# A change to a kernel

A Trainium2 kernel in Tile for eight cores. Each change is traced through the code before it is run; then its result is given, and at the end why.

## The inputs

From the reference program:

~~~python
D_MODEL = 1024
BATCH = 1
SEQ = 1024
DEPTH = 1
HEAD_DIM = 64
POOL_WINDOWS = (2, 4, 8, 16)
POOL_GROUP_DIM = D_MODEL // 16
POOL_DIM = len(POOL_WINDOWS) * POOL_GROUP_DIM
ATTN_GROUPS = ((128, 1), (512, 4), (2048, 16))
N_ATTN_HEADS = (D_MODEL - POOL_DIM) // HEAD_DIM
HEADS_PER_GROUP = N_ATTN_HEADS // len(ATTN_GROUPS)
ATTN_DIM = N_ATTN_HEADS * HEAD_DIM
D_MIX = POOL_DIM + ATTN_DIM
D_IN = POOL_DIM + 3 * ATTN_DIM
D_FF = 64 * int(math.ceil(8 * D_MODEL / (3 * 64)))
RMS_EPS = 1e-6
kernel_name = "hymba_pool_dilated_alibi_macaron"
_drawn_inputs = setup_float32
def setup_float32(seed: int = 0) -> dict:
    key = jax.random.key(0)
    ks = jax.random.split(key, 20)
    f32 = jnp.float32
    def nrm(k, shape, fan_in):
        return jax.random.normal(k, shape, f32) * (fan_in ** -0.5)
    def gain(k, n):
        return 1.0 + 0.02 * jax.random.normal(k, (DEPTH, n), f32)
    return {
        "x": jax.random.normal(ks[0], (BATCH, SEQ, D_MODEL), f32),
        "g_ffn1_pre": gain(ks[1], D_MODEL),
        "w1_gate": nrm(ks[2], (DEPTH, D_MODEL, D_FF), D_MODEL),
        "w1_up": nrm(ks[3], (DEPTH, D_MODEL, D_FF), D_MODEL),
        "w1_down": nrm(ks[4], (DEPTH, D_FF, D_MODEL), D_FF),
        "g_ffn1_post": gain(ks[5], D_MODEL),
        "g_mix_pre": gain(ks[6], D_MODEL),
        "w_in": nrm(ks[7], (DEPTH, D_MODEL, D_IN), D_MODEL),
        "w_pool_lin": nrm(ks[8], (DEPTH, len(POOL_WINDOWS), POOL_GROUP_DIM, POOL_GROUP_DIM), POOL_GROUP_DIM),
        "pool_scale": gain(ks[9], POOL_DIM),
        "w_out": nrm(ks[10], (DEPTH, D_MIX, D_MODEL), D_MIX),
        "g_mix_post": gain(ks[11], D_MODEL),
        "g_ffn2_pre": gain(ks[12], D_MODEL),
        "w2_gate": nrm(ks[13], (DEPTH, D_MODEL, D_FF), D_MODEL),
        "w2_up": nrm(ks[14], (DEPTH, D_MODEL, D_FF), D_MODEL),
        "w2_down": nrm(ks[15], (DEPTH, D_FF, D_MODEL), D_FF),
        "g_ffn2_post": gain(ks[16], D_MODEL),
    }
def setup_float32(seed=0):
    import zlib
    import numpy as np
    out = dict(_drawn_inputs(seed))
    spreads = {}
    factors = {'g_ffn1_pre': 3.802,
     'g_ffn1_post': 5.631,
     'g_mix_pre': 3.698,
     'pool_scale': 12.003,
     'g_mix_post': 11.96,
     'g_ffn2_pre': 20.5,
     'g_ffn2_post': 36.563}
    for name, (base, spread) in spreads.items():
        noise = np.random.default_rng([zlib.crc32(name.encode()), seed]).standard_normal(out[name].shape)
        drawn = base * np.exp(spread * noise) if base else spread * noise
        out[name] = __import__('jax').numpy.asarray(drawn.astype(out[name].dtype))
    for name, factor in factors.items():
        out[name] = (out[name] * factor).astype(out[name].dtype)
    return out
def setup_inputs():
    return {k: jnp.asarray(v).astype(jnp.bfloat16) for k, v in setup_float32(0).items()}
~~~

## The kernel

This version passes the check below.

~~~python
import numpy as np
import ml_dtypes
from concourse import mybir
import concourse.bass as bass
from concourse.replica_groups import get_cc_xor_peer_info, get_hbm_peer
BF = mybir.dt.bfloat16
F32 = mybir.dt.float32
ALU = mybir.AluOpType
ACT = mybir.ActivationFunctionType
GROUPS = [list(range(8))]
FF = 1376
PIECES = [(0, 256), (256, 640), (640, 1024), (1024, 1376)]
FCH = [(i * 128, min(FF, i * 128 + 128)) for i in range(11)]
NEG = -1e30
WARM0 = 14
FZ = 304
def input_shard_spec():
    return {
        "x": (None, ("core_a", "core_b"), None),
        "w1_gate": (None, None, "hbm"),
        "w1_up": (None, None, "hbm"),
        "w1_down": (None, "hbm", None),
        "w2_gate": (None, None, "hbm"),
        "w2_up": (None, None, "hbm"),
        "w2_down": (None, "hbm", None),
        "w_pool_lin": (None, "core_a", None, None),
        "pool_scale": (None, "core_a"),
    }
def seg0(b):
    return min(max(2 * b - 1, 0), 12)
def rank_tables():
    bias = np.full((8, 128, 2, 2, 768), NEG, np.float32)
    pool = np.zeros((8, 128, 2, 2, 256), np.float32)
    slopes = [2.0 ** (-8.0 * (i + 1) / 12) for i in range(12)]
    p = np.arange(128)
    for r in range(8):
        jj, sg = r // 4, r % 4
        for jp in range(2):
            j = 2 * jj + jp
            w = 2 ** (j + 1)
            for h in range(2):
                iq = 128 * h + p
                t = 4 * iq + sg
                b = 4 * h + p // 32
                m0 = np.array([seg0(x) for x in b])
                tk = 64 * m0[:, None] + np.arange(256)[None, :]
                d = np.abs(tk - t[:, None])
                bias[r, :, h, jp, 0:256] = np.where(d <= 64, -slopes[j] * d * 8, NEG)
                ik = np.arange(256)[None, :]
                d = np.abs(ik - iq[:, None])
                bias[r, :, h, jp, 256:512] = np.where(d <= 64, -slopes[4 + j] * 4 * d * 8, NEG)
                bias[r, :, h, jp, 512:768] = np.where(d % 4 == 0, -slopes[8 + j] * 4 * d * 8, NEG)
            for i in range(256):
                t = 4 * i + sg
                b = i // 32
                lo = min(max(t - w // 2, 0), 1024)
                hi = min(max(t - w // 2 + w, 0), 1024)
                m0 = seg0(b)
                for tk in range(lo, hi):
                    kk = tk - 64 * m0
                    pool[r, kk % 128, jp, kk // 128, i] += 1.0 / (hi - lo)
                kk = t - 64 * m0
                pool[r, kk % 128, jp, kk // 128, i] -= 1.0
    tab = np.concatenate([bias.reshape(8, 128, 3072), pool.reshape(8, 128, 1024)], axis=2)
    return tab.reshape(1024, 4096).astype(ml_dtypes.bfloat16)
def kernel(tc, ins, outs):
    nc = tc.nc
    out = outs[0][0]
    tab = nc.inline_tensor(rank_tables(), "rank_tab")
    idt = nc.inline_tensor(np.eye(128, dtype=ml_dtypes.bfloat16), "ident")
    sel_np = np.concatenate([np.tile(np.eye(t), (128 // t, 128 // t)) for t in (64, 32)], axis=1)
    selt = nc.inline_tensor(sel_np.astype(np.float32), "sel_tab")
    V, S, PE, GP = nc.vector, nc.scalar, nc.tensor, nc.gpsimd
    with (
        tc.sbuf_pool(name="wp", bufs=1) as wp,
        tc.sbuf_pool(name="cp", bufs=1) as cp,
        tc.sbuf_pool(name="ap", bufs=2) as ap,
        tc.manual_schedule(),
    ):
        psums = [tc.psum_pool(name="mm", bufs=5), tc.psum_pool(name="aux", bufs=2), tc.psum_pool(name="st", bufs=1)]
        mmp, auxp, stp = [q.__enter__() for q in psums]
        x_in = ins["x"][0]
        xs = cp.tile([128, 2, 1024], BF, name="xs", tag="A")
        apar = nc.scalar.partition_id() % 2
        nc.scalar.dma_start(out=xs[:, 0, :], in_=x_in[bass.ds(apar * 128, 128), :])
        nc.scalar.dma_start(out=xs[:, 1, :], in_=x_in[bass.ds(128 - apar * 128, 128), :])
        S.preload_act_table_set("natural_log_exp_and_others")
        ones = cp.tile([128, 512], BF, name="ones")
        V.memset(ones[:], 1.0)
        eps = cp.tile([128, 1], F32, name="eps")
        V.memset(eps[:], 1e-6)
        wl = cp.tile([128, 128], BF, name="wl")
        V.memset(wl[:], 0.0)
        g0b = cp.tile([128, 1024], BF, name="g0b", tag="act")
        ident = cp.tile([128, 128], BF, name="ident")
        nc.sync.dma_start(out=ident[:], in_=idt[:, :])
        nc.sync.dma_start(out=g0b[:], in_=ins["g_ffn1_pre"][0:1, :].to_broadcast([128, 1024]))
        pid = nc.sync.partition_id()
        def warm(dst, n, k):
            for _ in range(k):
                PE.matmul(dst, ones[:, 0:128], ones[:, 0:n], start=True, stop=True)
        wt = auxp.tile([128, 512], F32, name="wt", tag="aux")
        warm(wt[:], 512, WARM0)
        tick = cp.tile([1, 64], BF, name="tick")
        ticks = [0]
        hist = []
        def load(dst, src, lag=None):
            if lag and len(hist) % 2 == 0:
                pace(hist[-lag])
            nc.sync.dma_start(out=dst, in_=src)
            hist.append(dst[0:1, 0, 0:1] if len(dst.shape) == 3 else dst[0:1, 0:1])
        def pace(ap_):
            n = ticks[0]
            ticks[0] += 1
            nc.sync.dma_start(out=tick[0:1, n : n + 1], in_=ap_)
        last = {}
        gall = cp.tile([33, 128], BF, name="gall")
        def load_gu(pre, n, lst, lag=None, hold=None):
            a, b = PIECES[n]
            for key in ("gate", "up"):
                flat = wp.tile([128, 8 * (b - a) + (32 if n == 3 else 0)], BF, name=f"{pre}{key}{n}", tag=f"{key}{n}")
                t = flat[:, 0 : 8 * (b - a)].rearrange("p (c f) -> p c f", c=8)
                if pre == "w2" and n == 3:
                    GP.memset(flat[:, 8 * (b - a) :], 0.0)
                    last[key] = flat
                src = ins[f"{pre}_{key}"][0].rearrange("(c p) f -> p c f", p=128)
                for c0 in (0, 4):
                    d, v = t[:, c0 : c0 + 4, :], src[:, c0 : c0 + 4, a:b]
                    if hold is not None and key == "up":
                        hold.append((d, v, lag))
                    else:
                        load(d, v, lag)
                lst[key].append(t)
        def load_down(pre, lst, lag=None):
            for f, (a, b) in enumerate(FCH):
                t = wp.tile([128, 1024], BF, name=f"{pre}down{f}", tag=f"down{f}")
                lst["down"].append(t)
                load(t[0 : b - a, :], ins[f"{pre}_down"][0][a:b, :], lag)
        w1 = {"gate": [], "up": [], "down": []}
        w2 = {"gate": [], "up": [], "down": []}
        for n in range(4):
            load_gu("w1", n, w1)
            if n == 1:
                for q, k in enumerate(["g_ffn1_post", "g_mix_pre", "g_mix_post", "g_ffn2_pre"]):
                    nc.sync.dma_start(out=gall[8 * q : 8 * q + 8, :], in_=ins[k][0].rearrange("(c p) -> c p", p=128))
                nc.sync.dma_start(out=gall[32:33, :], in_=ins["pool_scale"][:, :])
        load_down("w1", w1)
        wz = []
        for n in range(5):
            t = wp.tile([128, 8, 512], BF, name=f"wz{n}", tag=f"wz{n}")
            wz.append(t)
            src = ins["w_in"][0].rearrange("(c p) f -> p c f", p=128)
            lag = 4 if n >= 2 else None
            if n < 4:
                for c0 in (0, 2, 4, 6):
                    load(t[:, c0 : c0 + 2, :], src[:, c0 : c0 + 2, 256 + 512 * n : 768 + 512 * n], lag)
            else:
                for c0 in (0, 4):
                    load(t[:, c0 : c0 + 4, 0:256], src[:, c0 : c0 + 4, 2304:2560], lag)
                    load(t[:, c0 : c0 + 4, 256:512], src[:, c0 : c0 + 4, 0:256], lag)
        rt = cp.tile([128, 4096], BF, name="rt")
        for q in range(4):
            load(rt[:, 1024 * q : 1024 * q + 1024], tab[bass.ds(pid * 128, 128), 1024 * q : 1024 * q + 1024], 3)
        for jp in range(2):
            nc.sync.dma_start(out=wl[64 * jp : 64 * jp + 64, 64 * jp : 64 * jp + 64], in_=ins["w_pool_lin"][0, jp])
        wo = []
        def load_wo(a, b):
            for k in range(a, b):
                t = wp.tile([128, 1024], BF, name=f"wo{k}", tag=f"down{k}")
                if k == 4:
                    GP.tensor_copy(t[0:1, 0:2], zrq[0:1, 0, 1, 0:2])
                load(t[:], ins["w_out"][0][128 * k : 128 * k + 128, :], 4)
                wo.append(t)
        load_wo(0, 4)
        sel = cp.tile([128, 2, 128], F32, name="sel")
        nc.sync.dma_start(out=sel[:], in_=selt[:, :].rearrange("p (a b) -> p a b", a=2))
        gt = cp.tile([128, 768], BF, name="gt")
        for T, w0 in ((64, 0), (32, 512)):
            W = 8 * T
            for q in range(128 // T):
                nc.sync.dma_start(out=gt[T * q : T * q + T, w0 : w0 + W], in_=ins["g_ffn2_post"][0:1, W * q : W * q + W].to_broadcast([T, W]))
        p1 = cp.tile([128, 2, 8, 64], BF, name="p1", tag="p")
        r1 = cp.tile([128, 2, 8, 64], BF, name="r1")
        zrq = cp.tile([128, 8, 2, 144], BF, name="zrq")
        zrv = cp.tile([128, 8, 2, 160], BF, name="zrv")
        ms = cp.tile([128, 8, 4, 32], BF, name="ms")
        mr = cp.tile([128, 8, 4, 32], BF, name="mr")
        h2s = cp.tile([128, 2, 8, 64], BF, name="h2s")
        h2r = cp.tile([128, 2, 8, 64], BF, name="h2r")
        def piece_of(f):
            a, b = FCH[f]
            pi = next(i for i, (pa, pb) in enumerate(PIECES) if pa <= a < pb)
            return pi, a - PIECES[pi][0], b - a
        def gate_up256(w, hT, dst):
            def mms(pg, f, es, which=(0, 1)):
                pi, o, m = piece_of(f)
                rhs = hT[:, es, :, :, :].rearrange("p e u c t -> p (e u) c t")
                for k in which:
                    wt_ = (w["gate"], w["up"])[k]
                    lo = 256 * k + 128 * es.start
                    for c in range(8):
                        PE.matmul(pg[0:m, lo : lo + 128 * (es.stop - es.start)], wt_[pi][:, c, o : o + m], rhs[:, :, c, :], start=(c == 0), stop=(c == 7))
            def evac(pg, f):
                m = piece_of(f)[2]
                sg = ap.tile([128, 256], BF, name="sg", bufs=3)
                S.activation(sg[0:m, :], pg[0:m, 0:256], ACT.Silu)
                V.tensor_tensor(dst[0:m, f].rearrange("p a b -> p (a b)"), sg[0:m, :], pg[0:m, 256:512], ALU.mult)
            pgs = [mmp.tile([128, 512], F32, name="pg", tag="mm") for _ in range(2)]
            for k in range(2):
                for f in range(2):
                    mms(pgs[f], f, slice(0, 1), (k,))
            for f in range(2):
                mms(pgs[f], f, slice(1, 2))
                evac(pgs[f], f)
            for f in range(2, 11):
                pg = mmp.tile([128, 512], F32, name="pg", tag="mm")
                mms(pg, f, slice(0, 2))
                evac(pg, f)
        FG = [(0, 4), (4, 8), (8, 10), (10, 11)]
        def gu_mm(w, rhs, grp, mid=None):
            pg = mmp.tile([128, 512], F32, name="pg", tag="mm")
            for n, f in enumerate(range(*grp)):
                if mid and n == 1:
                    mid()
                pi, o, m = piece_of(f)
                for q, key in ((0, "gate"), (1, "up")):
                    lo = 256 * q + 64 * n
                    for c in range(8):
                        lhsT = w[key][pi][:, c, o : o + m] if m == 128 else last[key][:, 352 * c + o : 352 * c + o + 128]
                        PE.matmul(pg[:, lo : lo + 64], lhsT, rhs[:, c, :], start=(c == 0), stop=(c == 7))
            return pg
        def gu_ev(pg, grp, dst, e, u, r=None):
            k = grp[1] - grp[0]
            m = piece_of(grp[0])[2]
            v = pg[0:m, :].rearrange("p (q f t) -> p q f t", q=2, f=4)[:, :, 0:k, :]
            if r is not None:
                t = ap.tile([128, 2, 4, 64], BF, name="gut")
                V.tensor_tensor(t[0:m, :, 0:k], v, r[0:m].unsqueeze(1).unsqueeze(1).to_broadcast([m, 2, k, 64]), ALU.mult)
                v = t[0:m, :, 0:k, :]
            sg = ap.tile([128, 256], BF, name="sg", bufs=3)
            sgv = sg[0:m, :].rearrange("p (f t) -> p f t", f=4)[:, 0:k, :]
            S.activation(sgv, v[:, 0], ACT.Silu)
            V.tensor_tensor(dst[0:m, grp[0] : grp[1], e, 64 * u : 64 * u + 64], sgv, v[:, 1], ALU.mult)
        def down(w, act, e, lo, n, between=None):
            pt = mmp.tile([128, 512], F32, name="pt", tag="mm")
            for c in range(8):
                if between and c in between:
                    between[c]()
                for f, (a, b) in enumerate(FCH):
                    PE.matmul(
                        pt[:, c * n : (c + 1) * n],
                        w["down"][f][0 : b - a, 128 * c : 128 * c + 128],
                        act[0 : b - a, f, e, lo : lo + n],
                        start=(f == 0),
                        stop=(f == 10),
                    )
            return pt[:, 0 : 8 * n].rearrange("p (c t) -> p c t", c=8)
        HV = (slice(0, 4), slice(4, 8))
        def square(y, sq=None, hv=slice(0, 8)):
            if sq is None:
                sq = ap.tile([128, 8, y.shape[2]], BF, name=f"sq{y.shape[2]}", tag="sq")
            S.activation(sq[:, hv], y[:, hv], ACT.Square)
            return sq
        def rstd(sq, tag):
            n = sq.shape[2]
            pst = stp.tile([128, 64], F32, name="pst", tag="st")
            for c in range(8):
                PE.matmul(pst[:, 0:n], ones[:, 0:128], sq[:, c, :], start=(c == 0), stop=(c == 7))
            l = ap.tile([128, n], F32, name=f"lnv{n}", tag="lnv")
            S.activation(l[:], pst[:, 0:n], ACT.Ln, scale=1.0 / 1024, bias=eps[:])
            r = ap.tile([128, n], BF, name=f"rr{n}{tag}", tag="rr" + tag)
            S.activation(r[:], l[:], ACT.Exp, scale=-0.5)
            return r
        def bc(r, k=8):
            return r[:].unsqueeze(1).to_broadcast([128, k, r.shape[1]])
        def gained(y, gain, name):
            n = y.shape[2]
            t = ap.tile([128, 8, n], BF, name=f"{name}{n}", tag=name)
            V.tensor_tensor(t[:], y, gain[:, :, 0:n], ALU.mult)
            return t
        def residual(yg, r, res, dst):
            V.tensor_tensor(yg[:], yg[:], bc(r), ALU.mult)
            V.tensor_tensor(dst, yg[:], res, ALU.add)
        with tc.collective(replica_groups=GROUPS, shared_outs=[r1[:], zrq[:], zrv[:], mr[:], h2r[:]], sems=9) as cc:
            sems = list(cc.sems)
            def pair_send(dst, src):
                sem = sems.pop(0)
                for arm in tc.SwitchCoreId([mybir.EngineType.Pool], n=128):
                    pr = get_hbm_peer(arm.pa)
                    cc.remote_dma(dst, src, remote_sem=sem, pid=pr.peer_pid, routing_id=pr.peer_routing_id, dma_engine_mask=pr.peer_dma_mask)
                cc.wait_inc(sem, 16, acquire=[dst])
            def bcast(dst, src, **kw):
                sem = sems.pop(0)
                inc = cc.remote_dma_broadcast_einops(dst, src, remote_sem=sem, **kw)
                cc.wait_inc(sem, inc, acquire=[dst])
            hT = cp.tile([128, 2, 2, 8, 64], BF, name="hT", tag="C")
            xT = cp.tile([128, 2, 8, 64], BF, name="xT")
            rs = cp.tile([128, 2], F32, name="rs")
            ss = cp.tile([128, 2], F32, name="ss")
            hs = cp.tile([128, 2, 1024], BF, name="hs", tag="B")
            sqs = cp.tile([128, 1024], BF, name="sqs", tag="vtu")
            def transposed(src, dst, cp_):
                tp = auxp.tile([128, 1024], BF, name="tp", tag="aux")
                for c in range(8):
                    PE.transpose(tp[:, 128 * c : 128 * c + 128], src[:, 128 * c : 128 * c + 128], ident[:])
                for u in range(2):
                    cp_(
                        dst(u).rearrange("p c (s i) -> p c s i", s=4),
                        tp[:].rearrange("p (c u i s) -> p u c s i", c=8, u=2, s=4)[:, u],
                    )
            S.activation(sqs[:], xs[:, 0, :], ACT.Square, accum_out=ss[:, 0:1])
            V.tensor_tensor(hs[:, 0, :], xs[:, 0, :], g0b[:], ALU.mult)
            V.tensor_tensor_reduce(hs[:, 1, :], xs[:, 1, :], xs[:, 1, :], 1.0, 0.0, ALU.mult, ALU.add, ss[:, 1:2])
            for e in range(2):
                S.activation(rs[:, e : e + 1], ss[:, e : e + 1], ACT.Ln, scale=1.0 / 1024, bias=eps[:])
                S.activation(rs[:, e : e + 1], rs[:, e : e + 1], ACT.Exp, scale=-0.5)
            V.tensor_scalar(hs[:, 0, :], hs[:, 0, :], rs[:, 0:1], None, ALU.mult)
            V.tensor_tensor(hs[:, 1, :], xs[:, 1, :], g0b[:], ALU.mult)
            V.tensor_scalar(hs[:, 1, :], hs[:, 1, :], rs[:, 1:2], None, ALU.mult)
            for e in range(2):
                transposed(hs[:, e, :], lambda u: hT[:, e, u], (S.copy, V.tensor_copy)[e])
            S.preload_act_table_set("silu_and_others")
            act1 = cp.tile([128, 11, 2, 128], BF, name="act1", tag="act")
            gate_up256(w1, hT, act1)
            S.preload_act_table_set("natural_log_exp_and_others")
            gs = cp.tile([128, 33], F32, name="gs")
            gp = auxp.tile([128, 1024], BF, name="gp", tag="aux")
            PE.transpose(gp[:, 0:33], gall[0:33, :], ident[0:33, 0:33])
            V.tensor_copy(gs[:], gp[:, 0:33])
            G = [None]
            for n in range(4):
                t = cp.tile([128, 8, 64], BF, name=f"G{n}")
                (V if n < 2 else GP).tensor_scalar(t[:], gs[:, 8 * n : 8 * n + 8].unsqueeze(2).to_broadcast([128, 8, 64]), 0.5 if n == 0 else 1.0, None, ALU.mult)
                G.append(t)
            transposed(xs[:, 0, :], lambda u: xT[:, u], V.tensor_copy)
            def send_partner(w, act, u, ps, rs_):
                pt = down(w, act, 1, 64 * u, 64)
                S.copy(ps[:, u], pt)
                pair_send(rs_[:, u], ps[:, u])
            def own_sum(w, act, lo, n, rs_, between=None):
                pt = down(w, act, 0, lo, n, between)
                y = ap.tile([128, 8, n], BF, name=f"y{n}", tag="y")
                sq = None
                o = lo % 64
                for hv in HV:
                    V.tensor_tensor(y[:, hv], pt[:, hv], rs_[:, lo // 64, hv, o : o + n], ALU.add)
                    sq = square(y, sq, hv)
                return y, sq
            x1 = cp.tile([128, 2, 8, 64], BF, name="x1")
            zq = cp.tile([128, 2, 8, 144], BF, name="zq", tag="A")
            zv = cp.tile([128, 2, 8, 160], BF, name="zv", tag="act")
            QK = [(256, 0), (512, 1), (768, 2), (1024, 5), (1280, 3), (1536, 4)]
            VU = [(1792, 3), (2048, 0), (2304, 1), (0, 2)]
            uv = cp.tile([128, 2, 8, 2, 64], BF, name="uv", tag="B")
            cl5 = cp.tile([128, 5, 8, 2, 16], BF, name="cl5")
            def chunk(dst, col, xg):
                col = (col - 256) % 2560
                for c in range(8):
                    PE.matmul(dst, wz[col // 512][:, c, col % 512 : col % 512 + 128], xg[:, c, :], start=(c == 0), stop=(c == 7))
            def qk_mm(xg, between):
                pts = [mmp.tile([128, 512], F32, name="pq", tag="mm") for _ in range(2)]
                for k, (col, n) in enumerate(QK):
                    if k in between:
                        between[k]()
                    for jj in range(2):
                        chunk(pts[jj][:, 64 * n : 64 * n + 64], col + 128 * jj, xg)
                return pts
            def vu_mm(xg, items, pt=None):
                if pt is None:
                    pt = auxp.tile([128, 512], F32, name="pvu", tag="aux")
                for col, n in items:
                    for jj in range(2):
                        chunk(pt[:, 256 * jj + 64 * n : 256 * jj + 64 * n + 64], col + 128 * jj, xg)
                return pt
            def spread(dst, src, r, nc_, nf, copy=True):
                V.tensor_tensor(
                    dst[:, :, 0 : 16 * nc_].rearrange("p s (n i) -> p s n i", n=nc_),
                    src[:, 0 : 64 * nc_].rearrange("p (n s i) -> p s n i", n=nc_, s=4),
                    r[:].rearrange("p (s i) -> p s i", s=4).unsqueeze(2).to_broadcast([128, 4, nc_, 16]),
                    ALU.mult,
                )
                lo, hi = 16 * nc_, 16 * nc_ + 64 * nf
                V.tensor_tensor(
                    dst[:, 0, lo:hi].rearrange("p (n i s) -> p n i s", n=nf, s=4),
                    src[:, 64 * nc_ : 64 * (nc_ + nf)].rearrange("p (n s i) -> p n i s", n=nf, s=4),
                    r[:].rearrange("p (s i) -> p i s", s=4).unsqueeze(1).to_broadcast([128, nf, 16, 4]),
                    ALU.mult,
                )
                if copy:
                    V.tensor_copy(dst[:, 1:4, lo:hi], dst[:, 0, lo:hi].unsqueeze(1).to_broadcast([128, 3, hi - lo]))
            def qk_ev(u, pts, r):
                for jj in range(2):
                    spread(zq[:, u, 4 * jj : 4 * jj + 4, :], pts[jj], r, 5, 1)
                bcast(zrq[:, :, u, :], zq[:, u], rearrange="R p S f -> S p R f")
            def vu_ev(u, pt, r):
                for jj in range(2):
                    spread(zv[:, u, 4 * jj : 4 * jj + 4, :], pt[:, 256 * jj : 256 * jj + 256], r, 2, 2, copy=False)
                v = zv[:, u].rearrange("p (j s) f -> p j s f", j=2)[:, :, :, 32:160]
                V.tensor_copy(v[:, :, 1:4], v[:, :, 0:1].to_broadcast([128, 2, 3, 128]))
                bcast(zrv[:, :, u, :], zv[:, u], rearrange="R p S f -> S p R f")
            def q_stage(u):
                V.tensor_copy(cl5[:, 0:3, :, u, :], zrq[:, :, u, 0:48].rearrange("p r (n i) -> p n r i", n=3))
            x1n = cp.tile([128, 2, 8, 64], BF, name="x1n")
            def x1_natural(u):
                GP.tensor_copy(x1n[:, u].rearrange("p c (i s) -> p c i s", s=4), x1[:, u].rearrange("p c (s i) -> p c i s", s=4))
            def v_stage(u):
                GP.tensor_copy(uv[:, 0, :, u, :], zrv[:, :, u, 32:96])
                GP.tensor_copy(cl5[:, 3:5, :, u, :], zrv[:, :, u, 0:32].rearrange("p r (n i) -> p n r i", n=2))
            send_partner(w1, act1, 0, p1, r1)
            y0, sq0 = own_sum(w1, act1, 0, 64, r1)
            yg0 = gained(y0[:], G[1], "yg")
            send_partner(w1, act1, 1, p1, r1)
            ra0 = rstd(sq0, "a")
            residual(yg0, ra0, xT[:, 0], x1[:, 0])
            xg0 = gained(x1[:, 0], G[2], "xg")
            sqb0 = square(x1[:, 0])
            y1, sq1 = own_sum(w1, act1, 64, 64, r1)
            yg1 = gained(y1[:], G[1], "yg")
            rb0 = rstd(sqb0, "b")
            hold = []
            def chain_1a():
                ra1 = rstd(sq1, "a")
                residual(yg1, ra1, xT[:, 1], x1[:, 1])
                hold.append(gained(x1[:, 1], G[2], "xg"))
                hold.append(square(x1[:, 1]))
            def chain_1b():
                hold.append(rstd(hold[1], "c"))
            pq0 = qk_mm(xg0, {2: chain_1a})
            qk_ev(0, pq0, rb0)
            pv0 = vu_mm(xg0, VU[0:2])
            chain_1b()
            xg1, _, rb1 = hold
            pq1 = qk_mm(xg1, {})
            qk_ev(1, pq1, rb1)
            vu_mm(xg0, VU[2:4], pv0)
            vu_ev(0, pv0, rb0)
            pv1 = vu_mm(xg1, VU)
            q_stage(0)
            q_stage(1)
            vu_ev(1, pv1, rb1)
            load_wo(4, 8)
            held = []
            load_gu("w2", 0, w2, 4)
            load_gu("w2", 1, w2, 4, held)
            def v_stage2(u):
                GP.tensor_copy(uv[:, 1, :, u, :], zrv[:, :, u, 96:160])
            KO = [80, 48, 64]
            zseg = zrq[:].rearrange("p r u f -> p (r u) f")
            m0s = sorted({seg0(b) for b in range(8)} | {seg0(b) + 2 for b in range(8)})
            vidx = {m: n for n, m in enumerate(m0s)}
            nv = len(m0s)
            uvf = uv[:].rearrange("p n r u t -> p n (r u t)")
            clf = cl5[:].rearrange("p n r u t -> p n (r u t)")
            vt = cp.tile([128, nv + 4, 128], BF, name="vt", tag="C")
            ut = cp.tile([128, nv, 128], BF, name="ut", tag="vtu")
            for q in reversed(psums):
                q.__exit__(None, None, None)
            psums = [tc.psum_pool(name="sc", bufs=2), tc.psum_pool(name="ta", bufs=4)]
            scp, tap = [q.__enter__() for q in psums]
            def scores(h, jp, fill=0):
                sl = slice(64 * jp, 64 * jp + 64)
                ps = scp.tile([128, 1024], F32, name="ps", tag="ps")
                warm(ps[:, 768:1024], 256, fill)
                for bb in range(4):
                    b = 4 * h + bb
                    PE.matmul(ps[32 * bb : 32 * bb + 32, 0:256], clf[sl, 0, 32 * b : 32 * b + 32], zseg[sl, seg0(b) : seg0(b) + 4, KO[0] : KO[0] + 64], start=True, stop=True)
                PE.matmul(ps[:, 256:512], clf[sl, 1, 128 * h : 128 * h + 128], zseg[sl, :, KO[1] : KO[1] + 16], start=True, stop=True)
                PE.matmul(ps[:, 512:768], clf[sl, 2, 128 * h : 128 * h + 128], zseg[sl, :, KO[2] : KO[2] + 16], start=True, stop=True)
                sb = ap.tile([128, 768], F32, name="sb")
                mx = ap.tile([128, 1], F32, name="mx")
                o = (h * 2 + jp) * 768
                V.tensor_tensor_reduce(sb[:], ps[:, 0:768], rt[:, o : o + 768], -0.125, 3e38, ALU.add, ALU.min, mx[:])
                return sb, mx
            def expo(sm):
                sb, mx = sm
                pb = ap.tile([128, 768], BF, name="pb", bufs=4)
                den = ap.tile([128, 1], F32, name="den")
                S.activation(pb[:], sb[:], ACT.Exp, scale=-1.0, bias=mx[:], accum_out=den[:])
                return pb, den
            def normalize(pd):
                pb, den = pd
                rd = ap.tile([128, 1], F32, name="rd")
                V.reciprocal(rd[:], den[:])
                V.tensor_scalar(pb[:], pb[:], rd[:], None, ALU.mult)
            def p_transposed(pd, cp_):
                pb, _ = pd
                pp = tap.tile([128, 1024], BF, name="pp", tag="ta")
                for k in range(6):
                    PE.transpose(pp[:, 128 * k : 128 * k + 128], pb[:, 128 * k : 128 * k + 128], ident[:])
                pT = ap.tile([128, 6, 128], BF, name="pT", bufs=4)
                cp_(pT[:], pp[:, 0:768].rearrange("p (k q) -> p k q", k=6))
                return pT
            def lin_u(part, cp_):
                ms_ = m0s[4 * part : 4 * part + 4]
                pu = tap.tile([128, 512], F32, name="pu", tag="ta")
                for q, m in enumerate(ms_):
                    PE.matmul(pu[:, 128 * q : 128 * q + 128], uvf[:, 0, 64 * m : 64 * m + 128], wl[:], start=True, stop=True)
                cp_(ut[:, 4 * part : 4 * part + len(ms_), :], pu[:, 0 : 128 * len(ms_)].rearrange("p (n d) -> p n d", d=128))
            VS = [uvf[:, 1, 64 * m : 64 * m + 128] for m in m0s] + [clf[:, 3 + g, 128 * k : 128 * k + 128] for g in range(2) for k in range(2)]
            def values(a, b, cp_):
                pv = tap.tile([128, 1024], BF, name="pv", tag="ta")
                for q in range(a, b):
                    PE.transpose(pv[:, 128 * (q - a) : 128 * (q - a) + 128], VS[q], ident[:])
                cp_(vt[:, a:b, :], pv[:, 0 : 128 * (b - a)].rearrange("p (n d) -> p n d", d=128))
            def pooled(po):
                for jp in range(2):
                    sl = slice(64 * jp, 64 * jp + 64)
                    for b in range(8):
                        for k in range(2):
                            vi = vidx[seg0(b) + 2 * k]
                            pc0 = 3072 + (jp * 2 + k) * 256 + 32 * b
                            PE.matmul(po[sl, 32 * b : 32 * b + 32], ut[:, vi, sl], rt[:, pc0 : pc0 + 32], start=(k == 0), stop=(k == 1))
                S.activation(ms[:, :, 0, :], po.rearrange("p (r i) -> p r i", r=8), ACT.Copy, scale=gs[:, 32:33])
            def mixed(h, PT, po, cp_):
                po = po.rearrange("p (a b) -> p a b", a=3)
                for jp in range(2):
                    sl = slice(64 * jp, 64 * jp + 64)
                    for bb in range(4):
                        b = 4 * h + bb
                        for k in range(2):
                            vi = vidx[seg0(b) + 2 * k]
                            PE.matmul(po[sl, 0, 32 * bb : 32 * bb + 32], vt[:, vi, sl], PT[jp][:, k, 32 * bb : 32 * bb + 32], start=(k == 0), stop=(k == 1))
                    for g in range(2):
                        for k in range(2):
                            PE.matmul(po[sl, 1 + g, :], vt[:, nv + 2 * g + k, sl], PT[jp][:, 2 + 2 * g + k, :], start=(k == 0), stop=(k == 1))
                cp_(ms[:, 4 * h : 4 * h + 4, 1:4, :], po.rearrange("p n (r i) -> p r n i", r=4))
            a00 = scores(0, 0, 3)
            a01 = scores(0, 1)
            a00 = expo(a00)
            for u in range(2):
                v_stage(u)
            for u in range(2):
                v_stage2(u)
            x1_natural(0)
            x1_natural(1)
            wt = tap.tile([128, 512], F32, name="wt", tag="ta")
            warm(wt[:], 512, 3)
            a10 = scores(1, 0)
            a01 = expo(a01)
            normalize(a00)
            warm(wt[:], 512, 1)
            a11 = scores(1, 1)
            lin_u(0, S.copy)
            a10 = expo(a10)
            normalize(a01)
            lin_u(1, V.tensor_copy)
            t00 = p_transposed(a00, V.tensor_copy)
            a11 = expo(a11)
            values(0, 8, S.copy)
            normalize(a10)
            t01 = p_transposed(a01, V.tensor_copy)
            lin_u(2, S.copy)
            normalize(a11)
            t10 = p_transposed(a10, V.tensor_copy)
            values(8, 15, S.copy)
            t11 = p_transposed(a11, V.tensor_copy)
            pp = tap.tile([128, 512], F32, name="ppo", tag="ta")
            pooled(pp[:, 0:256])
            pm = scp.tile([128, 1024], F32, name="pm", tag="ps")
            mixed(0, [t00, t01], pm[:, 0:384], V.tensor_copy)
            pm = scp.tile([128, 1024], F32, name="pm", tag="ps")
            mixed(1, [t10, t11], pm[:, 0:384], S.copy)
            bcast(mr[:], ms[:], rearrange="R p S n i -> S p R n i")
            GP.tensor_copy(held[0][0][0:1, 0, 0:2], ms[0:1, 4, 3, 0:2])
            for args in held:
                load(*args)
            for n in range(2, 4):
                load_gu("w2", n, w2, 4)
            for q in reversed(psums):
                q.__exit__(None, None, None)
            psums = [tc.psum_pool(name="mm2", bufs=5), tc.psum_pool(name="aux2", bufs=2), tc.psum_pool(name="st2", bufs=1)]
            mmp, auxp, stp = [q.__enter__() for q in psums]
            x2 = cp.tile([128, 2, 8, 64], BF, name="x2")
            act2 = cp.tile([128, 11, 2, 128], BF, name="act2", tag="act")
            def w_out(u, between=None):
                def rhs_of(n, jj):
                    return mr[:, 4 * jj : 4 * jj + 4, n, 16 * u : 16 * u + 16].rearrange("p s i -> p i s")
                sq = ap.tile([128, 8, 64], BF, name="sqo", tag="sq")
                yg = ap.tile([128, 8, 64], BF, name="ygo", tag="yg")
                pts = []
                for half in range(2):
                    if half and between:
                        between()
                    pt = mmp.tile([128, 512], F32, name="pt", tag="mm")
                    pts.append(pt[:, 0:256].rearrange("p (c t) -> p c t", c=4))
                    for c in range(4 * half, 4 * half + 4):
                        for k in range(8):
                            n, jj = k // 2, k % 2
                            PE.matmul(pt[:, 64 * (c % 4) : 64 * (c % 4) + 64], wo[k][:, 128 * c : 128 * c + 128], rhs_of(n, jj), start=(k == 0), stop=(k == 7))
                    S.activation(sq[:, HV[half]], pts[half], ACT.Square)
                def gains():
                    for half in range(2):
                        V.tensor_tensor(yg[:, HV[half]], pts[half], G[3][:, HV[half]], ALU.mult)
                return sq, yg, gains
            wt = mmp.tile([128, 512], F32, name="wt", tag="mm")
            warm(wt[:], 512, 5)
            sq0, yg0, gn0 = w_out(0)
            gn0()
            hold = []
            def chain_a0():
                ra0 = rstd(sq0, "a")
                residual(yg0, ra0, x1n[:, 0], x2[:, 0])
                hold.append(gained(x2[:, 0], G[4], "xg"))
            sq1, yg1, gn1 = w_out(1, chain_a0)
            wt = mmp.tile([128, 512], F32, name="wt", tag="mm")
            warm(wt[:], 512, 4)
            hold.append(square(x2[:, 0]))
            xg0, sqb0 = hold
            gn1()
            rb0 = rstd(sqb0, "b")
            ra1 = rstd(sq1, "a")
            V.tensor_tensor(h2s[:, 0], xg0[:], bc(rb0), ALU.mult)
            pair_send(h2r[:, 0], h2s[:, 0])
            V.tensor_tensor(yg1[:], yg1[:], bc(ra1), ALU.mult)
            V.tensor_tensor(x2[:, 1], yg1[:], x1n[:, 1], ALU.add)
            xg1 = gained(x2[:, 1], G[4], "xg")
            sqb1 = square(x2[:, 1])
            pgs = [gu_mm(w2, xg0, FG[0])]
            rb1 = rstd(sqb1, "c")
            V.tensor_tensor(h2s[:, 1], xg1[:], bc(rb1), ALU.mult)
            S.preload_act_table_set("silu_and_others")
            for n, grp in enumerate(FG):
                if n:
                    pgs.append(gu_mm(w2, xg0, grp))
                gu_ev(pgs[n], grp, act2, 0, 0, rb0)
            pair_send(h2r[:, 1], h2s[:, 1])
        p2 = cp.tile([128, 2, 512], BF, name="p2", tag="p")
        r2 = cp.tile([128, 2, 512], BF, name="r2")
        xr = cp.tile([128, 2, 512], BF, name="xr", tag="B")
        PARTS = [(0, 64, 0), (64, 32, 0), (96, 32, 256)]
        ev = [wp.tile([128, 8, 512], BF, name=f"ev{q}", tag=f"wz{q}") for q in range(3)]
        GP.tensor_scalar(gt[:], gt[:], 0.5, None, ALU.mult)
        fs = [ev[q][:, 0, 0 : 8 * n] for q, (lo, n, o) in enumerate(PARTS)]
        for q, (lo, n, o) in enumerate(PARTS):
            GP.memset(ev[q][:, :, 0 : 8 * n], 0.0)
        load_down("w2", w2, 5)
        def tok_down(pt, e, lo, T, stop, mid=None):
            W = 8 * T
            for f, (a, b) in enumerate(FCH):
                if mid and f == 4:
                    mid()
                for q in range(128 // T):
                    PE.matmul(
                        pt[T * q : T * q + T, 0:W],
                        act2[0 : b - a, f, e, lo : lo + T],
                        w2["down"][f][0 : b - a, W * q : W * q + W],
                        start=(f == 0),
                        stop=(stop and f == 10),
                    )
        def own_part(q, mid=None):
            lo, T, _ = PARTS[q]
            pt = mmp.tile([128, 512], F32, name="pt", tag="mm")
            tok_down(pt, 0, lo, T, False, mid)
            return pt
        def partner_part(u):
            pt = mmp.tile([128, 512], F32, name="pt", tag="mm")
            for lo, T, o in PARTS[:1] if u == 0 else PARTS[1:]:
                tok_down(pt[:, o : o + 8 * T], 1, lo, T, True)
            S.copy(p2[:, u], pt[:])
        def res_tokens(q):
            lo, T, o = PARTS[q]
            C = T // 16
            tp = auxp.tile([128, 1024], BF, name="tp", tag="aux")
            for c in [C * k + c for c in range(C) for k in range(128 // T)]:
                k = c // C
                PE.transpose(
                    tp[T * k : T * k + T, 128 * (c % C) : 128 * (c % C) + 128], x2[:, lo // 64, c, lo % 64 : lo % 64 + T], ident[:]
                )
            V.tensor_copy(xr[:, lo // 64, o : o + 8 * T], tp[:, 0 : 8 * T])
        with tc.collective(replica_groups=GROUPS, shared_outs=[r2[:]] + [e_[:] for e_ in ev], sems=5) as cc:
            sems = list(cc.sems)
            def gather0(q):
                lo, T, _ = PARTS[q]
                W = 8 * T
                sem = sems.pop(0)
                for arm in tc.SwitchCoreId([mybir.EngineType.Pool], n=128):
                    r = arm.logical % 8
                    if r == 0:
                        inc = sum(get_cc_xor_peer_info(arm.logical + z, z, node_id_4=arm.node_id_4).peer_dma_mask.bit_count() for z in range(1, 8))
                        cc.wait_inc(sem, inc, acquire=[ev[q][:]])
                    else:
                        to = get_cc_xor_peer_info(arm.logical, r, node_id_4=arm.node_id_4)
                        cc.remote_dma(
                            ev[q][:, r, 0:W], fs[q], remote_sem=sem, pid=to.peer_pid, routing_id=to.peer_routing_id,
                            dma_engine_mask=to.peer_dma_mask,
                        )
                ov = out.rearrange("(r p) d -> p r d", p=128)[lo : lo + T]
                for k in range(128 // T):
                    eng = nc.scalar if q == 2 and k % 2 else nc.sync
                    eng.dma_start(out=ov[:, :, W * k : W * k + W], in_=ev[q][T * k : T * k + T, :, 0:W])
            def chain(q, pt):
                lo, T, o = PARTS[q]
                W, u, h = 8 * T, lo // 64, (0 if T == 64 else 1)
                PE.matmul(pt[:, 0:W], ident[:], r2[:, u, o : o + W], start=False, stop=True)
                sj = ap.tile([128, 512], BF, name="sj", tag="sq")
                ssq = ap.tile([128, 1], F32, name="ssq")
                S.activation(sj[:, 0:W], pt[:, 0:W], ACT.Square, accum_out=ssq[:])
                yg = ap.tile([128, 512], BF, name="ygt", tag="yg")
                V.tensor_tensor(yg[:, 0:W], pt[:, 0:W], gt[:, 512 * h : 512 * h + W], ALU.mult)
                def rest():
                    pst = stp.tile([128, 64], F32, name="pst", tag="st")
                    PE.matmul(pst[:, 0:1], sel[:, h, :], ssq[:], start=True, stop=True)
                    l = ap.tile([128, 1], F32, name="lt")
                    S.activation(l[:], pst[:, 0:1], ACT.Ln, scale=1.0 / 1024, bias=eps[:])
                    r = ap.tile([128, 1], F32, name="rt1")
                    S.activation(r[:], l[:], ACT.Exp, scale=-0.5)
                    V.scalar_tensor_tensor(fs[q], yg[:, 0:W], r[:], xr[:, u, o : o + W], ALU.mult, ALU.add)
                    gather0(q)
                return rest
            for n, grp in enumerate(FG):
                gu_ev(gu_mm(w2, h2r[:, 0], grp), grp, act2, 1, 0)
                if n < 3:
                    res_tokens(n)
            S.preload_act_table_set("natural_log_exp_and_others")
            partner_part(0)
            pair_send(r2[:, 0], p2[:, 0])
            pt0 = own_part(0)
            pgs = [gu_mm(w2, h2r[:, 1], FG[0])]
            rest0 = chain(0, pt0)
            pgs.append(gu_mm(w2, h2r[:, 1], FG[1], rest0))
            S.preload_act_table_set("silu_and_others")
            for n, grp in enumerate(FG):
                if n > 1:
                    pgs.append(gu_mm(w2, h2r[:, 1], grp))
                gu_ev(pgs[n], grp, act2, 1, 1)
            for n, grp in enumerate(FG):
                gu_ev(gu_mm(w2, h2s[:, 1], grp), grp, act2, 0, 1)
                if n == 0:
                    partner_part(1)
                    pair_send(r2[:, 1], p2[:, 1])
            S.preload_act_table_set("natural_log_exp_and_others")
            pt1 = own_part(1)
            rest1 = chain(1, pt1)
            pt2 = own_part(2, rest1)
            rest2 = chain(2, pt2)
            wt = mmp.tile([128, 512], F32, name="wt", tag="mm")
            warm(wt[:], 512, 2)
            rest2()
        for q in reversed(psums):
            q.__exit__(None, None, None)
~~~

## The check

Each version is built for the chip and then run in the instruction-level simulator with its race detector on. The run must end, and the outputs must be finite and agree with the reference within bounds. A version can fail by a data race, a semaphore race, a deadlock, NaN or inf, wrong values, a read of memory that it has not written, or a refusal by the build. The simulator fills memory that was never written with NaN and refuses most reads of bytes that still belong to an earlier tile. Tile gives a tile its slot at its first write; tiles of one tag take their slots in the order in which the code first writes them, while other ready work may be reordered; a deadlock over slots is found when the kernel is built. The race detector takes semaphore waits and drains, with what follows from them, as order. Queue order serves between TensorE's matmuls and transposes, except in the row-tile case below; on another engine it does not order a compute instruction's write after an earlier compute instruction's read, whatever the distance. It also counts as data races, when nothing orders them, two engines on one PSUM bank and 32-partition quadrant, reads included; two matmuls from different row tiles of one tiling mode into one bank and quadrant; and two Pool instructions in which different Q7 cores both read or both write the same 16 partitions, the cores being counted from each operand's start partition. A wait on an engine's compute instruction covers its earlier compute instructions. Most reads of SBUF or PSUM bytes last written under another tensor's name are refused, padding included.

## Change 1, to the kernel above

~~~diff
--- before.py
+++ after.py
@@ -217,11 +217,11 @@
                 mms(pg, f, slice(0, 2))
                 evac(pg, f)
         FG = [(0, 4), (4, 8), (8, 10), (10, 11)]
-        def gu_mm(w, rhs, grp, mid=None):
+        def gu_mm(w, rhs, grp, mid={}):
             pg = mmp.tile([128, 512], F32, name="pg", tag="mm")
             for n, f in enumerate(range(*grp)):
-                if mid and n == 1:
-                    mid()
+                if n in mid:
+                    mid[n]()
                 pi, o, m = piece_of(f)
                 for q, key in ((0, "gate"), (1, "up")):
                     lo = 256 * q + 64 * n
@@ -533,6 +533,8 @@
                 v_stage2(u)
             x1_natural(0)
             x1_natural(1)
+            x1g = ap.tile([128, 8, 64], BF, name="x1g", bufs=1)
+            GP.tensor_tensor(x1g[:], x1n[:, 0], G[4][:], ALU.mult)
             wt = tap.tile([128, 512], F32, name="wt", tag="ta")
             warm(wt[:], 512, 3)
             a10 = scores(1, 0)
@@ -579,11 +581,11 @@
                 yg = ap.tile([128, 8, 64], BF, name="ygo", tag="yg")
                 pts = []
                 for half in range(2):
-                    if half and between:
-                        between()
                     pt = mmp.tile([128, 512], F32, name="pt", tag="mm")
                     pts.append(pt[:, 0:256].rearrange("p (c t) -> p c t", c=4))
                     for c in range(4 * half, 4 * half + 4):
+                        if c == 2 and between:
+                            between()
                         for k in range(8):
                             n, jj = k // 2, k % 2
                             PE.matmul(pt[:, 64 * (c % 4) : 64 * (c % 4) + 64], wo[k][:, 128 * c : 128 * c + 128], rhs_of(n, jj), start=(k == 0), stop=(k == 7))
@@ -596,33 +598,35 @@
             warm(wt[:], 512, 5)
             sq0, yg0, gn0 = w_out(0)
             gn0()
-            hold = []
+            ygg = ap.tile([128, 8, 64], BF, name="ygg", bufs=1)
+            V.tensor_tensor(ygg[:], yg0[:], G[4][:], ALU.mult)
+            xg0 = ap.tile([128, 8, 64], BF, name="xg0", tag="xg")
+            rs2 = {}
             def chain_a0():
                 ra0 = rstd(sq0, "a")
+                V.tensor_tensor(ygg[:], ygg[:], bc(ra0), ALU.mult)
+                V.tensor_tensor(xg0[:], ygg[:], x1g[:], ALU.add)
                 residual(yg0, ra0, x1n[:, 0], x2[:, 0])
-                hold.append(gained(x2[:, 0], G[4], "xg"))
+            def hook(key, sq, tag):
+                def f():
+                    rs2[key] = rstd(sq, tag)
+                return f
             sq1, yg1, gn1 = w_out(1, chain_a0)
-            wt = mmp.tile([128, 512], F32, name="wt", tag="mm")
-            warm(wt[:], 512, 4)
-            hold.append(square(x2[:, 0]))
-            xg0, sqb0 = hold
+            sqb0 = square(x2[:, 0])
             gn1()
-            rb0 = rstd(sqb0, "b")
-            ra1 = rstd(sq1, "a")
+            pgs = [gu_mm(w2, xg0, FG[0], {1: hook("a1", sq1, "a"), 3: hook("b0", sqb0, "b")})]
+            ra1, rb0 = rs2["a1"], rs2["b0"]
+            V.tensor_tensor(yg1[:], yg1[:], bc(ra1), ALU.mult)
+            V.tensor_tensor(x2[:, 1], yg1[:], x1n[:, 1], ALU.add)
+            sqb1 = square(x2[:, 1])
             V.tensor_tensor(h2s[:, 0], xg0[:], bc(rb0), ALU.mult)
             pair_send(h2r[:, 0], h2s[:, 0])
-            V.tensor_tensor(yg1[:], yg1[:], bc(ra1), ALU.mult)
-            V.tensor_tensor(x2[:, 1], yg1[:], x1n[:, 1], ALU.add)
             xg1 = gained(x2[:, 1], G[4], "xg")
-            sqb1 = square(x2[:, 1])
-            pgs = [gu_mm(w2, xg0, FG[0])]
-            rb1 = rstd(sqb1, "c")
-            V.tensor_tensor(h2s[:, 1], xg1[:], bc(rb1), ALU.mult)
+            pgs.append(gu_mm(w2, xg0, FG[1], {2: hook("b1", sqb1, "c")}))
+            V.tensor_tensor(h2s[:, 1], xg1[:], bc(rs2["b1"]), ALU.mult)
             S.preload_act_table_set("silu_and_others")
-            for n, grp in enumerate(FG):
-                if n:
-                    pgs.append(gu_mm(w2, xg0, grp))
-                gu_ev(pgs[n], grp, act2, 0, 0, rb0)
+            for n in range(2):
+                gu_ev(pgs[n], FG[n], act2, 0, 0, rb0)
             pair_send(h2r[:, 1], h2s[:, 1])
         p2 = cp.tile([128, 2, 512], BF, name="p2", tag="p")
         r2 = cp.tile([128, 2, 512], BF, name="r2")
@@ -707,27 +711,40 @@
                     V.scalar_tensor_tensor(fs[q], yg[:, 0:W], r[:], xr[:, u, o : o + W], ALU.mult, ALU.add)
                     gather0(q)
                 return rest
-            for n, grp in enumerate(FG):
-                gu_ev(gu_mm(w2, h2r[:, 0], grp), grp, act2, 1, 0)
-                if n < 3:
-                    res_tokens(n)
+            def g_step(u, e, grp):
+                if e:
+                    gu_ev(gu_mm(w2, h2r[:, u], grp), grp, act2, 1, u)
+                elif u:
+                    gu_ev(gu_mm(w2, h2s[:, u], grp), grp, act2, 0, u)
+                else:
+                    gu_ev(gu_mm(w2, xg0, grp), grp, act2, 0, 0, rb0)
+            g_step(1, 0, FG[0])
+            g_step(0, 1, FG[0])
+            res_tokens(0)
+            g_step(0, 1, FG[1])
+            res_tokens(1)
+            g_step(0, 0, FG[2])
+            g_step(0, 0, FG[3])
+            res_tokens(2)
+            g_step(0, 1, FG[2])
+            g_step(0, 1, FG[3])
             S.preload_act_table_set("natural_log_exp_and_others")
             partner_part(0)
             pair_send(r2[:, 0], p2[:, 0])
             pt0 = own_part(0)
             pgs = [gu_mm(w2, h2r[:, 1], FG[0])]
             rest0 = chain(0, pt0)
-            pgs.append(gu_mm(w2, h2r[:, 1], FG[1], rest0))
+            pgs.append(gu_mm(w2, h2r[:, 1], FG[1], {1: rest0}))
             S.preload_act_table_set("silu_and_others")
             for n, grp in enumerate(FG):
                 if n > 1:
                     pgs.append(gu_mm(w2, h2r[:, 1], grp))
                 gu_ev(pgs[n], grp, act2, 1, 1)
-            for n, grp in enumerate(FG):
-                gu_ev(gu_mm(w2, h2s[:, 1], grp), grp, act2, 0, 1)
-                if n == 0:
-                    partner_part(1)
-                    pair_send(r2[:, 1], p2[:, 1])
+            g_step(1, 0, FG[2])
+            partner_part(1)
+            pair_send(r2[:, 1], p2[:, 1])
+            g_step(1, 0, FG[1])
+            g_step(1, 0, FG[3])
             S.preload_act_table_set("natural_log_exp_and_others")
             pt1 = own_part(1)
             rest1 = chain(1, pt1)
~~~

### Trace

1. Hunks in order.
   - `gu_mm`: `mid` becomes a dict from n to callable.
   - Pool section: new tile `x1g` [128,8,64] bf16, `bufs=1`, written by `GP.tensor_tensor`.
   - `w_out`: `between` fires at c == 2, inside half 0.
   - After `w_out(0)`: new tile `ygg` [128,8,64] bf16, `bufs=1`. `xg0` becomes a plain tile of tag "xg". `chain_a0` builds xg0 from `ygg` and `x1g`. The rstd calls for a1, b0 and b1 move into `gu_mm` hooks ("st" bank), and one `wt` is dropped.
   - Second collective: `g_step` replaces two of the loops, which are reordered; `rest0` is passed as `{1: rest0}`.

2. `gu_mm` dict. `range(*FG[0])` gives n = 0..3, so hooks 1 and 3 both fire. FG[1] has n = 0..3, so hook 2 fires. `{1: rest0}` on FG[1] fires at n = 1 as before. Each hook runs between complete groups (c = 0..7 with start and stop), so no open group in the pg bank is cut, and pst lies in its own bank.

3. Operands of `x1g`. `GP.tensor_tensor(x1g[:], x1n[:, 0], G[4][:], ALU.mult)` has all operands in SBUF, bf16, [128,8,64], starting at partition 0. Each Q7 core therefore stays on its own 16 partitions. `x1_natural(0)` writes x1n[:, 0] just before, and `G[4]` was written by Pool in the first phase. Tile tracks both dependencies.

4. Algebra. The old value is (yg·r + x1n)·G4. The new one is (yg·G4)·r + x1n·G4, with `ygg` read from yg0 before `residual` overwrites yg0 in place. `x2[:, 0]` is still written by `residual`. Only bf16 rounding changes.

5. "xg" has 2 slots and four tiles in write order: first-phase xg0 and xg1, then the new xg0 in `chain_a0`, then xg1 from `gained`. The new xg0 is read as late as `g_step(0, 0, FG[3])`; could a fifth tile have to wait for its slot? No later tile carries the tag. "rrb" likewise has two tiles in all, so no later tile waits for rb0's slot in the second collective.

6. "sq" has 2 slots; in the part from `w_out(0)` to the second collective its tiles are sqo0, sqo1, sqb0, sqb1. sqb0 takes sqo0's slot; its reader, rstd in `chain_a0`, is issued inside `w_out(1)`, before `square(x2[:, 0])`. sqb1 takes sqo1's slot, whose reader is hook a1, emitted earlier in FG[0]'s `gu_mm`. No cycle.

7. "mm" has 5 slots: wt, two from `w_out(0)`, two from `w_out(1)`. FG[0]'s pg takes wt's slot, which has no reader outside PE. FG[1]'s pg takes the first `w_out(0)` tile, whose Square and `gn0` reads precede it. "st" has 1 slot: a0, a1, b0, b1 in turn, each freed by its Ln. For b0, sqb0's square is queued on S after a0's Exp, and a1's Ln comes from the later hook, so nothing on S waits for a later instruction.

8. `chain_a0` at c == 2: PE has finished the groups for c = 0 and 1 in half 0, and ra0 depends only on sq0. V issues the ygg, xg0 and residual work, none of which reads the open pt.

9. Reordered parts. u=0,e=0 gets FG[0], FG[1] early and FG[2], FG[3] through `g_step(0, 0, ...)`. u=0,e=1 gets all four before `partner_part(0)`, and `own_part(0)` follows both. u=1,e=0 gets FG[0], then FG[2], FG[1], FG[3] before `own_part(1)`. u=1,e=1 is complete before `partner_part(1)`. All slices of `act2` read by the down products are written. Semaphore counts are unchanged: the same sends, in the same order.

10. Space: do two new 1024-byte tiles fit? Each has its own name, hence its own tag, and the SBUF pools stay open together. The Trainium skill gives trn2 224 KiB active per partition and about 208 KiB usable after the 16 KiB descriptor scratch: 212992 bytes.
    - `wp`: each of gate and up is 8·1376·2 + 64 = 22080, together 44160. Down: 11·2048 = 22528. wz: 5·8192 = 40960. Total 107648.
    - `cp`, each shared tag at its largest: A 4608, ones 1024, eps 32, wl 256, act 5632, ident 256, tick 128, gall 256, rt 8192, sel 1024, gt 1536 make 22944. p 2048, r1 2048, zrq 4608, zrv 5120 give 36768. ms, mr, h2s, h2r add 8192 (44960). C 4096, xT 2048, rs and ss 64, B 4096 give 55264. vtu: m0s has 11 entries, so ut is 2816. gs 160, four G 4096, x1 2048, cl5 2560, x1n 2048, x2 2048, r2 2048 bring it to 73088.

11. `ap`, old tags: sg 1536, gut 2048, sq 2048, lnv 512, three rr tags 768, yg 2048, y 2048, xg 2048, sb 6144, pb 6144, pT 6144, and mx, den, rd, ssq, lt, rt1 at 64 each, 384. Sum 31872.
    Before: 107648 + 73088 + 31872 = 212608, which leaves 384 bytes, so it agrees with the passing version. After: 212608 + 2048 = 214656, which is 1664 over 212992.

12. Could the padding assumed in step 10 hide the overrun? Counting one-element tiles at 4 bytes instead of 32 saves less than 450 bytes, leaving more than 214200, still over by about 1200. Is any tag removed by the change? None: `xg0` keeps "xg", and "sq", "yg", "y" and the rr tags all retain users. Dropping `wt` frees no SBUF. The larger tiles have no double count: A, B, C, act, vtu and p are each taken once, `ev` lies in wz slots and `wo` in down slots. The limit is given as approximate, which is the one uncertain figure.

13. Weighing. Order, slots, numbers and PSUM use all trace clean; the riskiest new access, late reads of xg0, closes on the absence of a fifth "xg" tile. The SBUF sum, however, passes the usable 208 KiB with `x1g` and `ygg`, which would be met at build before any instruction runs. The forecast is a refusal by the build for lack of space, with a pass left open should the allocator's real limit be higher.

Verdict before the run: the build refuses it (chance of passing: 23 in 100).

### Result

The version was refused by the build.

~~~text
ValueError: Not enough space for pool "ap" with 33.125 kb per partition, max_allocated=0 in MemoryType.SB. There was 31.34375 kb per partition left
Pool allocated at kernel.py:87
~~~

## Trying a fix

Steps 10 to 12 found this: `x1g` and `ygg` raise pool "ap" by 2048 bytes to 33.125 kb, against 31.34375 kb left, so 1824 bytes are missing rather than 1664. A repair can reuse existing slots; tag "y" has two idle 1024-byte ones after `y1`.

~~~diff
--- before.py
+++ after.py
@@ -534,5 +534,5 @@
             x1_natural(0)
             x1_natural(1)
-            x1g = ap.tile([128, 8, 64], BF, name="x1g", bufs=1)
+            x1g = ap.tile([128, 8, 64], BF, name="x1g", tag="y")
             GP.tensor_tensor(x1g[:], x1n[:, 0], G[4][:], ALU.mult)
             wt = tap.tile([128, 512], F32, name="wt", tag="ta")
@@ -599,5 +599,5 @@
             sq0, yg0, gn0 = w_out(0)
             gn0()
-            ygg = ap.tile([128, 8, 64], BF, name="ygg", bufs=1)
+            ygg = ap.tile([128, 8, 64], BF, name="ygg", tag="y")
             V.tensor_tensor(ygg[:], yg0[:], G[4][:], ALU.mult)
             xg0 = ap.tile([128, 8, 64], BF, name="xg0", tag="xg")
~~~

Pool "ap" returns to 31.125 kb, under the 31.34375 kb left. `x1g` takes the slot of `y0` and `ygg` that of `y1`; their `gained` and `square` readers all precede the new writes, and no fifth "y" tile follows. Both writes cover the whole tile, so no stale bytes are read. The added waits look back only. The remaining risk is a second fault in the reordered hooks and steps, though steps 2 to 9 trace clean. Chance of passing: 88 in 100.

The patched version passed the check.

The run confirms that the patched version builds and passes with all of change 1's hunks; it was not run on a chip, and no hunk was tested alone. The patch cures the fault for the check: `x1g` and `ygg` reuse the slots of `y0` and `y1`, whose `gained` and `square` readers come earlier in the code. It gives up no part of the change. No other place needs mending.

## Why change 1 failed

One slot area per tag, times its `bufs`, at the size of the largest tile: that rule comes from the code's declarations and from the message's sizes. A tile with a name of its own, no shared tag and no `offset=` therefore always adds space, whatever is idle elsewhere in the pool. Before change 1 the kernel had 224 spare bytes, less than the 1024 bytes that each of `x1g` and `ygg` adds.

On a chip. The build refuses this version, so no program exists and nothing reaches a chip.

The trace in hindsight. The forecast was right. Steps 10 and 11 decided it: the `ap` sum of step 11 plus the two tiles is exactly the message's figure, so the doubt in step 12 about padding is settled.

Step 11 is false in "leaves 384 bytes" and "1664 over": the message gives 224 and 1824. The printed `wp` and `cp` tiles recount to 180736 as stated; the 160-byte gap lies in the limit of 212992, or in bytes not printed, and nothing printed tells which. Step 12's "still over by about 1200" rests on that limit and on a padding the message rules out. Step 13's doubt about a higher limit is closed.

Steps 2 to 9 recount without error, and the pass of the patched version agrees with them, though it tests them only together.

To carry over. When a change adds tiles under new names to a pool in a kernel whose SBUF is almost full, add up every tag in bytes, padding and `bufs` included, against the space left, and look for tiles with disjoint lifetimes that could share a tag.
